# A change to a kernel

A Trainium2 kernel in raw Bass. Each change is traced through the code before it is run; then its result is given, and at the end why.

## The inputs

From the reference program:

~~~python
D_MODEL = 1024
BATCH = 1
SEQ = 512
DEPTH = 1
CHUNK = 64
EPS = 1e-6
N_BRANCH = 2
CONV_DIM = D_MODEL
CONV_WIDTH = 3
SSM_EXPAND = 2
D_SSM = SSM_EXPAND * D_MODEL
SSM_HEAD_DIM = 64
SSM_HEADS = D_SSM // SSM_HEAD_DIM
SSM_GROUPS = 8
SSM_STATE = 128
SSM_CONV_WIDTH = 4
SSM_CONV_DIM = D_SSM + 2 * SSM_GROUPS * SSM_STATE
DT_MIN = 1e-3
DT_MAX = 1e-1
D_FF = 4 * D_MODEL
N_MOD = 6
GRID_W = 64
CTX_LEN = 256
N_MIXERS = 3
D_FF_2 = 4 * D_MODEL
N_DIRS = 2
GLA_HEADS = 4
GLA_DK = D_MODEL // 2
GLA_DV = D_MODEL
GLA_HK = GLA_DK // GLA_HEADS
GLA_HV = GLA_DV // GLA_HEADS
GLA_IN = 2 * GLA_DK + 2 * GLA_DV
GLA_GATE_RANK = 16
GLA_TAU = 16.0
GLA_CHUNK = 64
MLSTM_HEADS = 4
MLSTM_INNER = 2 * D_MODEL
MLSTM_HD = MLSTM_INNER // MLSTM_HEADS
MLSTM_QKV_BLOCK = 4
MLSTM_N_BLOCKS = MLSTM_INNER // MLSTM_QKV_BLOCK
MLSTM_CONV = 4
MLSTM_CHUNK = 64
POOL_WINDOWS = (2, 4, 8, 16)
POOL_GROUP = D_MODEL // len(POOL_WINDOWS)
_drawn_inputs = setup_inputs
def setup_inputs(seed=0):
    out = dict(first_inputs(seed))
    for name, value in second_inputs(seed + 1).items():
        if name != "x":
            out[name + "_2"] = value
    return out
def setup_inputs(seed=0):
    import zlib
    import numpy as np
    out = dict(_drawn_inputs(seed))
    spreads = {}
    factors = {'ssm_conv_b': 8.0,
     'd_skip': 6.867,
     'ssm_norm_w': 3.193,
     'c_ctx_2': 3.812,
     'ada_b_2': 3.274,
     'norm1_g_2': 6.783,
     'norm2_g_2': 19.283,
     'gla_b_a_2': 5.661,
     'gla_g_head_2': 8.0,
     'final_g_2': 7.805}
    for name, (base, spread) in spreads.items():
        noise = np.random.default_rng([zlib.crc32(name.encode()), seed]).standard_normal(out[name].shape)
        drawn = base * np.exp(spread * noise) if base else spread * noise
        out[name] = jnp.asarray(drawn.astype(out[name].dtype))
    for name, factor in factors.items():
        out[name] = (out[name] * factor).astype(out[name].dtype)
    return out
~~~

## The kernel

This version passes the check below. Parts that the changes do not touch are left out, as marked.

~~~python
import concourse.bass as bass
from concourse import mybir
from contextlib import ExitStack
P = 128
D = 1024
T = 512
TC = 256
TA = T + TC
KT = D // P
SSM_GROUPS = 8
HEADS = 32
CH = 128
NCH = T // CH
NGLA = 4
GV = 256
GC = 64
TAU = 16.0
EPS = 1e-6
SLOTS = 4
# ... lines 20 to 40 left out
def phase_table():
    table, unit, used = {}, 0, [0, 0, 0, 0]
    for name, n, banks, steps in PHASES:
# ... lines 44 to 50 left out
PH = phase_table()
# ... lines 52 to 72 left out
NGCON = _at
def build(nc, xT, ctxT, units, w_dt, w_a1, w_a2, ada1, ada2, params, consts, gconsts, outT):
# ... lines 75 to 78 left out
    with ctx:
        base = (nc.sbuf_base + 31) // 32 * 32
        end = nc.sbuf_usable_end // 32 * 32
        class Region:
            def __init__(self, start, size):
                self.at, self.end = start, start + size
# ... lines 85 to 92 left out
        def sem(name):
            return ctx.enter_context(nc.semaphore(name))
# ... lines 95 to 106 left out
        whi = rings.take("whi", [P, SLOTS, KT * P], f32r)
        wlo = rings.take("wlo", [P, SLOTS, KT * P], f32r)
# ... lines 109 to 118 left out
        mg = mreg.take("mg", [P, KT, T])
# ... lines 120 to 123 left out
        NT = Region(end - 10240, 10240)
        nsq = NT.take("nsq", [P, 2, T])
        nrs = NT.take("nrs", [P, T])
        nt = NT.take("nt", [P, 2, T])
# ... lines 128 to 174 left out
        wa1 = wa.take("wa1", [P, KT * P])
# ... lines 176 to 185 left out
        gcon = gt.take("gcon", [P, NGCON])
# ... lines 187 to 194 left out
        xc = gx.take("xc", [P, KT, TC])
        vf = Region(GT, 6144).take("vf", [P, 2, TA])
        psum = [ctx.enter_context(nc.psum_tensor(f"bank{i}", [P, T], f32)) for i in range(8)]
        ident = con[:, CCOL["ident"]:CCOL["ident"] + 128]
        ones = con[:, CCOL["ones"]:CCOL["ones"] + 128]
# ... lines 200 to 202 left out
        eps = con[:, CCOL["eps"]:CCOL["eps"] + 1]
# ... lines 204 to 208 left out
        w_loaded = [sem(f"w_loaded{i}") for i in range(RAW)]
        w_hi = sem("w_hi")
        w_split = sem("w_split")
        unit_done = sem("unit_done")
        bank_free = [sem(f"bank_free{i}") for i in range(4)]
        in_ld = sem("in_ld"); slab_ld = [sem(f"slab_ld{i}") for i in range(8)]
        x_ld = sem("x_ld")
        def wait(eng, s, v):
            if isinstance(v, int) and v <= 0:
                return
            eng.wait_ge(s, v)
        def run(eng, steps, body, peel_last=False, peel_first=False):
            n = steps - (1 if peel_last else 0)
            if peel_first or n == 1:
                body(0)
            if n > 1:
                with eng.Fori(1 if peel_first else 0, n) as it:
                    body(it)
            if peel_last:
                body(steps - 1)
        def split_hi(act, ph, it, k):
            p = PH[ph]
            at = p["u0"] + k + AHEAD
            if isinstance(it, int) and at + it * p["n"] >= UNITS:
                return
            hi_part(act, at, it * (p["n"] // 4) if p["n"] % 4 == 0 else 0)
        def hi_part(act, at, quads):
            act.wait_ge(w_loaded[at % RAW], (quads * 2 + at // RAW + 1) * 16)
            wait(act, unit_done, quads * 4 + at - AHEAD)
            act.activation(whi[:, at % SLOTS, :], wraw[:, at % RAW, :], ACT.Copy).then_inc(w_hi, 1)
        def split_lo(dve, ph, it, k):
            p = PH[ph]
            at = p["u0"] + k + AHEAD
            if isinstance(it, int) and at + it * p["n"] >= UNITS:
                return
            lo_part(dve, at, it * (p["n"] // 4) if p["n"] % 4 == 0 else 0)
        def lo_part(dve, at, quads):
            dve.wait_ge(w_hi, quads * 4 + at + 1)
            dve.tensor_tensor(wlo[:, at % SLOTS, :], wraw[:, at % RAW, :],
                              whi[:, at % SLOTS, :].bitcast(f32), ALU.subtract).then_inc(w_split, 1)
        def wait_unit(eng, ph, it, k):
            p = PH[ph]
            eng.wait_ge(unit_done, it * p["n"] + p["u0"] + k + 1)
        def split_products(pe, out, hi, lo, rhs_hi, rhs_lo, first, last, tiles_ready=None):
            for k in range(KT):
                if tiles_ready is not None:
                    tiles_ready(k)
                wh, wl = hi[:, k * P:(k + 1) * P], lo[:, k * P:(k + 1) * P]
                pe.matmul(out, wh, rhs_hi(k), start=first and k == 0, stop=False)
                pe.matmul(out, wh, rhs_lo(k), start=False, stop=False)
                mm = pe.matmul(out, wl, rhs_hi(k), start=False, stop=last and k == KT - 1)
            return mm
        def pe_unit(pe, ph, it, k, rhs_hi, rhs_lo, out_i=None, first=True, last=True, tiles_ready=None):
            p = PH[ph]
            out_i = k if out_i is None else out_i
            b = p["banks"][out_i]
            pe.wait_ge(w_split, it * p["n"] + p["u0"] + k + 1)
            if first:
                wait(pe, bank_free[b], it * p["per"][b] + p["used"][b] + p["banks"][:out_i].count(b))
# ... lines 268 to 299 stand in the diff
                    pe.matmul(self.bank[:, :self.n], ones, nsq[:, j % 2, :self.n], start=j == 0,
                              stop=j == KT - 1).then_inc(norm_sem["summed"], 1)
            def dve(self, dve):
                n = self.n
# ... lines 304 to 329 stand in the diff
            return ulo[:, k, :]
        norm_a = Norm(0, 0, lambda j: x0[:, j, :], T, lambda j: g1s[:, j:j + 1], lambda j: mod[:, j:j + 1],
                      u_h, u_l, psum[6])
        S = {n: sem(n) for n in ("cact", "mod_ps", "mod_rdy", "dw_ld", "dw_hi", "dw_lo", "dt_ps", "dt_e", "dt_w", "dt_ln", "dt_ac", "dt_ea", "scr_st", "dt_tp", "dt_tok", "dt_last", "dt_lastd", "dt_done", "dt_nega", "pad0", "cv_a", "cv_d", "cv_s", "y_skip", "z_s", "e_ld0", "e_ld1", "e_ld2", "e_ld3", "e_seg", "e_exp", "eac_ld", "pe_a", "dt_dec", "m_rdy", "pe_b", "b_dve", "f_y", "f_sq", "f_pe", "f_ln", "f_rs", "f_n", "f_hi", "f_fin")}
        def pe_a(pe, g, par_, c):
            pe.wait_ge(S["cv_s"], 4 * g + 4)
            if c == 0:
                wait(pe, S["b_dve"], 4 * g)
            b = psum[4 + c % 2]
            wait(pe, S["m_rdy"], 4 * g + c - 1)
# ... lines 340 to 344 left out
        def pe_b(pe, g, par_, c):
            pe.wait_ge(S["m_rdy"], 4 * g + c + 1)
            wait(pe, S["b_dve"], 4 * g + c)
            if c == 0:
                wait(pe, S["f_ln"], g)
            s = slice(c * CH, (c + 1) * CH)
            for h in range(4):
                mm = pe.matmul(psum[6][(h % 2) * 64:(h % 2) * 64 + 64, (h // 2) * CH:(h // 2 + 1) * CH],
                               xdt[:, c % 2, h * 64:(h + 1) * 64], es[:, c, h, :], start=True, stop=True)
            if c > 0:
                for q in range(2):
                    mm = pe.matmul(psum[6][:, 256 + q * CH:256 + (q + 1) * CH], st[:, q * 128:(q + 1) * 128],
                                   bc[:, par_, 1, s], start=True, stop=True)
            if c < NCH - 1:
                mm = pe.matmul(psum[7][:, 0:256], bT[:, c % 2, :], xend[:, c % 2, :], start=True, stop=True)
            mm.then_inc(S["pe_b"], 1)
        def pe_n(pe, g):
            pe.wait_ge(S["f_sq"], g + 1)
            wait(pe, S["b_dve"], 4 * g + 4)
            for q in range(2):
                mm = pe.matmul(psum[6][:], ones, sqs[:, q, :], start=q == 0, stop=q == 1)
            mm.then_inc(S["f_pe"], 1)
# ... lines 367 to 382 left out
        def act_conv(act, g, par_, k, it, ph, ku):
            wait_unit(act, ph, it, ku)
            dst = conv_dst(par_, k)
            if k >= 2:
                wait(act, S["pe_a"], 4 * g)
                wait(act, S["y_skip"], g)
            wait(act, S["cv_d"], 4 * g + k - 1)
            ps = bank(ph, ku)
            act.activation(dst, ps[:], ACT.Identity, scale=pcd("ssm_w", 96 + 4 * g + k),
                           bias=pcd("ssm_b", 4 * g + k))
# ... lines 393 to 399 left out
        def act_slot(act, k, g, par_, prev, it, ph, ku, here):
            if 1 <= k <= 3 and here:
                act_silu(act, g, par_, k - 1)
            if k == 4 and here:
                act_silu(act, g, par_, 3)
                act.wait_ge(S["e_seg"], 4 * g + NCH - 1)
                act.activation(es[:, :NCH - 1], es[:, :NCH - 1], ACT.Exp).then_inc(S["e_exp"], 1)
            if here and k < 4:
                act_conv(act, g, par_, k, it, ph, ku)
            if here and k >= 4:
                wait_unit(act, ph, it, ku)
                wait(act, S["f_y"], g)
                act.activation(zs[:, k - 4, :], bank(ph, ku)[:], ACT.Silu).then_inc(S["z_s"], 1)
                act.drain().then_inc(freed(ph, ku), 1)
            if k == 4 and prev:
                act.wait_ge(S["f_y"], g)
                act.activation(sqs[:], ys[:, 1 - par_, :, :], ACT.Square).then_inc(S["f_sq"], 1)
# ... lines 417 to 426 left out
        def dve_taps(dve, g, par_, k):
            dve.wait_ge(S["cv_a"], 4 * g + k + 1)
            dst = conv_dst(par_, k)
            for tap in range(3):
                last = dve.scalar_tensor_tensor(dst, pads[:, k % 2, tap:tap + T], pcd("ssm_w", 32 * tap + 4 * g + k),
# ... lines 432 to 470 left out
        def dve_slot(dve, k, g, par_, prev, here):
            if prev:
# ... lines 473 to 480 left out
                if k == 4:
                    dve_b(dve, g - 1, q, 3)
                    dve.wait_ge(S["z_s"], 2 * g)
                    dve.tensor_tensor(ys[:, q, :, :], ys[:, q, :, :], zs[:], ALU.mult).then_inc(S["f_y"], 1)
            if here and k < 4:
                dve_taps(dve, g, par_, k)
            if k == 5:
                if here:
                    dve.wait_ge(S["cv_s"], 4 * g + 4)
                    for q in range(2):
                        last = dve.tensor_scalar(ys[:, par_, q, :], xs[:, q, :], pcd("d_skip", 2 * g + q), None, ALU.mult)
                    last.then_inc(S["y_skip"], 1)
# ... lines 493 to 507 left out
        def pool_group(pool, g):
            def load(c):
                wait(pool, S["pe_b"], 4 * g - 4 + c + 1)
# ... lines 511 to 513 left out
            def exponents(c):
                pool.wait_ge(S[f"e_ld{c}"], 16 * g + 16)
                pool.tensor_tensor(es[:, c, :, :], es[:, c, :, :],
                                   causal_add.unsqueeze(1).to_broadcast([P, 4, CH]), ALU.add)
# ... lines 518 to 529 left out
            wait(pool, S["b_dve"], 4 * g)
            for hh in range(2):
                for q in range(2):
                    pool.dma_start(eac[64 * hh:64 * hh + 64, q, :],
                                   scratch[1, bass.ds(4 * g + 2 * q + hh, 1), :].rearrange("a t -> (a t)").partition_broadcast(64)
                                   ).then_inc(S["eac_ld"], 16)
        norm_b = Norm(1, 1, lambda j: xr[:, j, :], T, lambda j: g1s[:, 8 + j:9 + j], lambda j: mod[:, 24 + j:25 + j],
                      u_h, u_l, psum[6])
# ... lines 538 to 544 stand in the diff
                      u_h, u_l, psum[6])
        norm_f2 = Norm(6, 5, lambda j: xr[:, j, :], T, lambda j: pc("final_2", j), None, None, None, psum[6])
        G = {n: sem(n) for n in ("xc_ld", "gcon_ld", "wa1_ld", "wa1_h", "wa1_l", "az_d", "az_a", "g_k", "v_a", "v_t", "v_d", "wa2_ld", "z_d", "exq", "za", "zl", "zb", "ex", "kd", "ktp", "ktc", "att_p", "att_d", "o_p", "st_p", "st_d", "o_sq", "o_sum", "o_ln", "o_rs", "o_n", "o_hi", "o_lo", "am0", "go_d")}
        mask = [gcon[:, GCOL[f"mask_{x}"]:GCOL[f"mask_{x}"] + P].bitcast(i32) for x in "fb"]
        reset = [gcon[:, GCOL[f"reset_{x}"]:GCOL[f"reset_{x}"] + TA] for x in "fb"]
        def prep_banks(h, d):
            return [psum[b] for b in (((4, 5), (6, 7))[d] if h == 0 else (2, 3))]
# ... lines 552 to 555 left out
        def ada_load(pool, laps, src, col0, ks, steps):
            def step(it):
                for n, k in enumerate(ks):
                    wait(pool, N2["ada_used"], it * len(ks) + (laps - 1) * ARING + n + 1)
                    pool.dma_start(aring[:, n % ARING, :], src[k * P:(k + 1) * P, bass.ds(it * 512 + col0, 512)]
                                   ).then_inc(N2[f"ada_ld{n % ARING}"], 16)
            run(pool, steps, step, peel_first=laps == 0)
        def ada_piece(dve, laps, it, ks, n, accs):
            k, per = ks[n], len(ks) // ARING
            dve.wait_ge(N2[f"ada_ld{n % ARING}"], it * (16 * per) + (laps + n // ARING + 1) * 16)
            for ccol, acc0 in accs:
                acc = aacc[:, bass.ds(it * 512 + acc0, 512)]
                w, c = aring[:, n % ARING, :], c_act[:, ccol + k:ccol + k + 1]
                if k == 0:
                    last = dve.tensor_scalar(acc, w, c, None, ALU.mult)
                else:
                    last = dve.scalar_tensor_tensor(acc, w, c, acc, ALU.mult, ALU.add)
            last.then_inc(N2["ada_used"], 1)
            dve.drain()
        def ada_pe(pe, n):
            pe.wait_ge(N2["ada_used"], ADA_PIECES[n - 1])
            wait(pe, N2["ada_mod"], n - 1)
            for j in range(32):
                mm = pe.matmul(psum[7][:, 256 + j:257 + j], aacc[:, j * P:(j + 1) * P], ones[:, 0:1], start=True, stop=True)
            mm.then_inc(N2["ada_read"], 1)
        def ada_dve(dve, n, parts):
            dve.wait_ge(N2["ada_read"], n)
# ... lines 583 to 586 left out
        def mlp_up_act(act, ph, done):
            def step(it):
                for k in range(4):
                    split_hi(act, ph, it, k)
                    wait_unit(act, ph, it, k)
                    wait(act, N2["r_q"], it * 4 + done + k - 1)
                    act.activation(r1[:, k % 2, :], bank(ph, k)[:], ACT.Relu).then_inc(N2["r_a"], 1)
                    act.drain().then_inc(freed(ph, k), 1)
                    act.activation(vhi[:, bass.ds(it * 4 + k, 1), :].rearrange("p a t -> p (a t)"), r1[:, k % 2, :],
                                   ACT.Square).then_inc(N2["r_h"], 1)
            run(act, 4, step, peel_first=done == 0)
        def mlp_up_dve(dve, ph, done, beside=lambda it, k: None):
            def step(it):
                for k in range(4):
                    split_lo(dve, ph, it, k)
                    dve.wait_ge(N2["r_a"], it * 4 + done + k + 1)
                    dve.tensor_tensor(hq[:], r1[:, k % 2, :], r1[:, k % 2, :], ALU.mult).then_inc(N2["r_q"], 1)
# ... lines 604 to 612 left out
        def mlp_down_pe(pe, ph, done, peel_last=False):
            def step(it):
                for k in range(4):
                    half = k % 2
                    pe.wait_ge(N2["r_l"], done + 8 + 8 * half)
                    pe_unit(pe, ph, it, k, lambda t: v_h(t + 8 * half), lambda t: v_l(t + 8 * half), out_i=k // 2,
                            first=half == 0, last=half == 1)
            run(pe, 4, step, peel_last)
        def mlp_down_dve(dve, ph, half_b, gate, peel_last=False, beside=lambda it, k: None):
            def step(it):
# ... lines 623 to 641 left out
        def only_hi(act, ph, peel_last=False):
            p = PH[ph]
            def step(it):
# ... lines 645 to 660 left out
        def gate_act(act, h, d):
            n = 2 * h + d
            b4, b5 = prep_banks(h, d)
            bias = pc("b_a", h + 4 * d)
# ... lines 665 to 701 left out
        def keys_pe(pe, h, d):
            pe.wait_ge(G["kd"], 2 * h + d + 1)
            for i in range(TA // P):
                b = prep_banks(h, d)[i // 4]
                mm = pe.transpose(b[:, (i % 4) * P:(i % 4 + 1) * P], ez[:, i * P:(i + 1) * P], ident)
# ... lines 707 to 715 left out
        def att_pe(pe, h):
            def scores(p):
                s = slice(p * P, (p + 1) * P)
                wait(pe, G["att_d"], h * 4 + p - 1)
                for d in range(2):
                    mm = pe.matmul(psum[p % 2][:, d * P:(d + 1) * P], ki[h % 2][:, d, s], qd[h % 2][:, d, s],
# ... lines 722 to 727 left out
            for p in range(4):
# ... lines 729 to 732 left out
                for v in range(2):
                    mm = pe.matmul(psum[6 + v][:, s], head_values(h, 2 + p, v * P, v * P + P), atts[:, p % 2, :],
# ... lines 735 to 745 left out
        def states_pe(pe, h, first, last):
            for s in range(first, last):
# ... lines 748 to 752 left out
                if i >= 4:
                    t = slice((c - 4) * GC, (c - 3) * GC)
                    for v in range(2):
                        mm = pe.matmul(psum[6 + v][:, t], gst[:, d, v * P:(v + 1) * P], qd[h % 2][:, d, t], start=False,
                                       stop=s == 23, skip_group_check=True)
                if i < 11:
                    r = slice((c % 2) * GC, (c % 2 + 1) * GC)
                    mm = pe.matmul(psum[4 + d][:, 0:GV], kdT[h % 2][r, d, c // 2, :], head_values(h, c // 2)[r, :],
# ... lines 761 to 785 left out
        def out_pe(pe, h):
            pe.wait_ge(G["o_sq"], h + 1)
            pe.wait_ge(G["att_d"], h * 4 + 4)
            for v in range(2):
                mm = pe.matmul(psum[0][:], ones, nsq[:, v, :], start=v == 0, stop=v == 1)
# ... lines 791 to 853 left out
        def both(pe, ph, k):
            p = PH[ph]
            b, s = p["banks"][k], (p["u0"] + k) % SLOTS
            pe.wait_ge(w_split, p["u0"] + k + 1)
            pe.wait_ge(bank_free[b], p["used"][b] + p["banks"][:k].count(b))
            split_products(pe, psum[b][:], whi[:, s, :], wlo[:, s, :], u_h, u_l, True, True)
            split_products(pe, psum[4 + k % 2][:, :TC], whi[:, s, :], wlo[:, s, :], lambda t: uch[:, t, :],
                           lambda t: ucl[:, t, :], True, True).then_inc(unit_done, 1)
        block = ctx.enter_context(nc.Block())
        @block.sync
        def _(sp):
# ... lines 865 to 876 left out
            with sp.Fori(1, UNITS // RAW) as i:
                for s in range(RAW):
                    sp.wait_ge(w_split, i * RAW + s - RAW + 1)
                    sp.dma_start(wraw[:, s, :], units[bass.ds(i * RAW + s, 1)].rearrange("a p n -> (a p) n")
                                 ).then_inc(w_loaded[s], 16)
            for j in range(2):
                norm_f2.ready(sp, 4 * j + 4)
# ... lines 884 to 887 left out
        def _(pool):
# ... lines 889 to 893 left out
                pool_group(pool, g)
            pool.wait_ge(S["f_fin"], SSM_GROUPS)
            k8 = list(range(KT))
            ada_load(pool, 0, ada1, 2048, k8, 8)
            norm_b.ready(pool, 8)
            ada_load(pool, 16, ada2, 0, k8[:4], 4)
            ada_load(pool, 20, ada2, 0, k8[4:], 4)
            ada_load(pool, 24, ada2, 2048, k8, 8)
            pool.wait_ge(N2["ada_read"], 3)
            pool.wait_ge(G["az_a"], 1)
            pool.memset(am[:], 0.0).then_inc(G["am0"], 1)
            def gates(h):
                wait(pool, G["z_d"], h * 2)
                for d in range(2):
                    pool.dma_start(wa2c[32 * d:32 * d + 16, :], w_a2[d, :, bass.ds(h * P, P)]).then_inc(G["wa2_ld"], 16)
            run(pool, NGLA, gates, peel_first=True)
        @block.scalar
        def _(act):
# ... lines 912 to 918 left out
            act.activation(nega[:], pc("a_log"), ACT.Exp).then_inc(S["dt_nega"], 1)
            hi_part(act, AHEAD - 1, 0)
            act.wait_ge(S["dt_ps"], 1)
            act.activation(dx[:], psum[4][:], ACT.Identity, bias=pc("dt_bias"))
# ... lines 923 to 925 left out
            act.activation(de[:], de[:], ACT.Exp, scale=-1.0).then_inc(S["dt_e"], 1)
            act.wait_ge(S["dt_w"], 1)
            act.activation(dl[:], dd[:], ACT.Ln).then_inc(S["dt_ln"], 1)
            act.wait_ge(S["dt_ac"], 1)
            act.dma_start(scratch[0], dac[0:HEADS, :]).then_inc(S["scr_st"], 16)
            act.activation(dea[:], dac[:], ACT.Exp).then_inc(S["dt_ea"], 1)
# ... lines 932 to 965 left out
            def conv(it):
                for k in range(4):
                    split_hi(act, "conv", it, k)
                    wait_unit(act, "conv", it, k)
                    if k == 0:
                        wait(act, N2["cc_x"], it)
                        act.activation(ccs[:], bank("conv", 0)[:], ACT.Copy).then_inc(N2["cc_a"], 1)
                        act.drain().then_inc(freed("conv", 0), 1)
                    if k == 3:
                        at = bass.ds(it, 1)
                        act.activation(sgs[:, at, :].rearrange("p a t -> p (a t)"), bank("conv", 3)[:], ACT.Sigmoid)
# ... lines 977 to 983 left out
            def conv_out(it):
                for k in range(4):
                    split_hi(act, "conv_out", it, k)
                    act.wait_ge(N2["co_d"], it * 4 + k + 1)
                    act.activation(uhi[:, bass.ds(it * 4 + k, 1), :], mg[:, bass.ds(it * 4 + k, 1), :],
                                   ACT.Copy).then_inc(N2["mh"], 1)
            run(act, 2, conv_out)
            only_hi(act, "w_o")
            act.wait_ge(N2["ada_used"], ADA_PIECES[0])
            norm_b.act(act, lambda e, j: e.wait_ge(N2["wo_d"], j + 1))
            mlp_up_act(act, "up1a", 0)
            only_hi(act, "down1a")
# ... lines 996 to 1008 stand in the diff
            for k in range(4):
                split_hi(act, "gla_q", 0, k)
                wait_unit(act, "gla_q", 0, k)
                act.activation(qf[:, k, :], bank("gla_q", k)[:], ACT.Copy, scale=float(P) ** -0.5)
                act.drain().then_inc(freed("gla_q", k), 1)
            act.wait_ge(G["wa1_ld"], 16)
            act.activation(wa1h[:], wa1[:], ACT.Copy).then_inc(G["wa1_h"], 1)
            act.wait_ge(G["az_d"], 1)
            act.activation(az[:, TC:], psum[4][:], ACT.Copy)
            act.activation(az[:, :TC], psum[5][:, :TC], ACT.Copy)
            act.drain().then_inc(G["az_a"], 1)
            for k in range(4):
                split_hi(act, "gla_k", 0, k)
                wait_unit(act, "gla_k", 0, k)
                act.activation(kf[:, k, TC:], bank("gla_k", k)[:], ACT.Copy)
                act.activation(kf[:, k, :TC], psum[4 + k % 2][:, :TC], ACT.Copy).then_inc(G["g_k"], 1)
                act.drain().then_inc(freed("gla_k", k), 1)
            for k in range(8):
                split_hi(act, "gla_v", 0, k)
                wait_unit(act, "gla_v", 0, k)
                wait(act, G["v_t"], k - 1)
                act.activation(vf[:, k % 2, TC:], bank("gla_v", k)[:], ACT.Copy)
# ... lines 1031 to 1033 left out
            for k in range(8):
                split_hi(act, "gla_r", 0, k)
# ... lines 1036 to 1054 left out
            norm_m.act(act, lambda e, j: e.wait_ge(G["go_d"], j + 1))
# ... lines 1056 to 1059 left out
            norm_f2.act(act, lambda e, j: e.wait_ge(N2["dn_d"], 8 + j + 1))
        @block.vector
        def _(dve):
# ... lines 1063 to 1076 left out
            dve.tensor_scalar(dd[:], de[:], 1.0, None, ALU.add).then_inc(S["dt_w"], 1)
# ... lines 1078 to 1093 left out
            dve.tensor_tensor_scan(dac[:], resets, dr[:], 0.0, ALU.mult, ALU.add).then_inc(S["dt_ac"], 1)
# ... lines 1095 to 1098 left out
            dve.tensor_tensor(endT[:], endT[:], dtT[:], ALU.mult).then_inc(S["dt_done"], 1)
# ... lines 1100 to 1127 left out
            def conv(it):
                for k in range(4):
# ... lines 1130 to 1132 left out
                    if k == 1:
                        dve.wait_ge(N2["cc_a"], it + 1)
                        wait_unit(dve, "conv", it, 1)
                        dve.tensor_tensor(ccx[:, 2:], ccs[:], bank("conv", 1)[:], ALU.mult).then_inc(N2["cc_x"], 1)
# ... lines 1137 to 1143 left out
                    if k == 2:
                        wait_unit(dve, "conv", it, 2)
                        wait(dve, N2["cc_h"], it)
                        dve.tensor_tensor(cy[:], ct[:], bank("conv", 2)[:], ALU.mult).then_inc(N2["cc_y"], 1)
# ... lines 1148 to 1159 left out
            def conv_out(it):
                for k in range(4):
# ... lines 1162 to 1167 left out
                    dve.tensor_tensor(m, m, ct[:], ALU.add).then_inc(N2["co_d"], 1)
# ... lines 1169 to 1177 left out
            dve.scalar_tensor_tensor(g1s[:, 8:16], mod[:, 32:40], 1.0, par[:, PCOL["ln2"]:PCOL["ln2"] + 8],
                                     ALU.add, ALU.mult)
            dve.wait_ge(N2["x2_ld"], 16)
            dve.drain()
            def w_o(it):
                for k in range(4):
                    at = bass.ds(it * 4 + k, 1)
                    x = xr[:, at, :].rearrange("p a t -> p (a t)")
                    split_lo(dve, "w_o", it, k)
                    wait_unit(dve, "w_o", it, k)
                    dve.scalar_tensor_tensor(x, bank("w_o", k)[:], mod[:, bass.ds(it * 4 + 16 + k, 1)], x,
                                             ALU.mult, ALU.add).then_inc(N2["wo_d"], 1)
                    dve.drain().then_inc(freed("w_o", k), 1)
            run(dve, 2, w_o)
            norm_b.dve(dve)
# ... lines 1193 to 1198 left out
            mlp_up_dve(dve, "up1a", 0, lambda it, k: ada_piece(dve, 16, it, k8[:4], k, both_c))
            mlp_down_dve(dve, "down1a", False, 0, beside=lambda it, k: ada_piece(dve, 20, it, k8[4:], k, both_c))
            b2 = PCOL["b_ada_2"]
            ada_dve(dve, 2, [(48, 0, 16, b2), (96, 16, 16, b2)])
            mlp_up_dve(dve, "up1b", 16, two_pieces(24))
            mlp_down_dve(dve, "down1b", True, 40, beside=two_pieces(32))
            ada_dve(dve, 3, [(64, 0, 32, b2 + 16)])
            for at, scale, gain in ((16, 104, "norm1"), (24, 56, "norm1"), (32, 80, "norm2")):
# ... lines 1207 to 1214 stand in the diff
            dve.wait_ge(G["wa1_h"], 1)
            dve.tensor_tensor(wa1l[:], wa1[:], wa1h[:].bitcast(f32), ALU.subtract).then_inc(G["wa1_l"], 1)
            def only_lo(ph):
                p = PH[ph]
                def step(it):
                    for k in range(p["n"]):
                        split_lo(dve, ph, it, k)
                run(dve, p["steps"], step)
            only_lo("gla_k")
            for k in range(9):
                if k < 8:
                    split_lo(dve, "gla_v", 0, k)
# ... lines 1227 to 1232 left out
            dve.wait_ge(G["gcon_ld"], 16)
            dve.wait_ge(G["am0"], 1)
            for k in range(8):
                split_lo(dve, "gla_r", 0, k)
# ... lines 1237 to 1248 left out
            def gla_o(it):
                for k in range(4):
# ... lines 1251 to 1253 left out
                    dve.scalar_tensor_tensor(x, bank("gla_o", k)[:], mod[:, bass.ds(it * 4 + 64 + k, 1)], x,
                                             ALU.mult, ALU.add).then_inc(G["go_d"], 1)
# ... lines 1256 to 1264 left out
        def _(pe):
# ... lines 1266 to 1268 left out
            for j in range(16):
                if j % 2 == 0:
                    pe.wait_ge(slab_ld[j // 2], 16)
                for k in range(KT):
                    mm = pe.matmul(psum[7][:, 256 + j:257 + j], slab[:, j // 2, k, (j % 2) * P:(j % 2 + 1) * P],
                                   c_act[:, k:k + 1], start=k == 0, stop=k == KT - 1)
            mm.then_inc(S["mod_ps"], 1)
            pe.wait_ge(S["dw_lo"], 1)
            split_products(pe, psum[4][:], dwh[:], dwl[:], u_h, u_l, True, True,
                           lambda k: norm_a.ready(pe, k + 1)).then_inc(S["dt_ps"], 1)
            def ssm(it, ph, k0, g, par_, prev):
                for k in range(6):
                    pe_unit(pe, ph, it, k0 + k, u_h, u_l)
                    if not prev and k == 0:
                        pe.wait_ge(S["dt_ac"], 1)
                        for a, src in ((0, dd), (1, dac)):
                            for c in range(NCH):
                                mm = pe.transpose(psum[5][:, a * 128 + c * 32:a * 128 + c * 32 + 32],
                                                  src[0:HEADS, c * CH:(c + 1) * CH], ident[0:HEADS, 0:HEADS])
                        mm.then_inc(S["dt_tp"], 1)
# ... lines 1289 to 1299 left out
            run(pe, 3, ssm2)
            ssm(0, "ssm7", 0, 7, 1, True)
            for k in range(8):
                pe_unit(pe, "gate_ssm", 0, k, u_h, u_l)
                if k < 6:
                    pe_slot(pe, k, 8, 0, True)
            pe.wait_ge(S["f_fin"], SSM_GROUPS)
            def ssm_out(it):
                for k in range(4):
                    half = k % 2
# ... lines 1310 to 1321 stand in the diff
            ada_pe(pe, 1)
# ... lines 1323 to 1340 stand in the diff
            split_products(pe, psum[5][:, :TC], wa1h[:], wa1l[:], lambda t: uch[:, t, :], lambda t: ucl[:, t, :],
                           True, True).then_inc(G["az_d"], 1)
            for k in range(4):
                if k == 0:
                    pe.wait_ge(G["az_a"], 1)
                wait(pe, G["g_k"], k - 1)
                both(pe, "gla_k", k)
            for k in range(9):
                if k < 8:
                    if k < 2:
                        pe.wait_ge(G["g_k"], 3 + k)
                    wait(pe, G["v_a"], k - 1)
                    both(pe, "gla_v", k)
                if k >= 1:
                    j = k - 1
                    pe.wait_ge(G["v_a"], j + 1)
                    wait(pe, G["v_d"], j)
                    for i in range(TA // P):
                        b = psum[6] if i < 4 else psum[7]
                        mm = pe.transpose(b[:, (i % 4) * P:(i % 4 + 1) * P], vf[:, j % 2, i * P:(i + 1) * P], ident)
                    mm.then_inc(G["v_t"], 1)
            pe.wait_ge(G["v_d"], 8)
            for k in range(8):
                pe_unit(pe, "gla_r", 0, k, u_h, u_l)
# ... lines 1365 to 1370 left out
                    keys_pe(pe, 0, 1)
            for b in range(4):
                pe.wait_ge(bank_free[b], PH["gla_o"]["used"][b])
            for h in range(NGLA):
                head_pe(pe, h)
            out_pe(pe, NGLA - 1)
# ... lines 1377 to 1384 stand in the diff
            norm_f2.pe(pe)
def weight_units(i):
    import numpy as np
    def unit(w, row, col):
        return w[row:row + D, col:col + P].reshape(KT, P, P).transpose(1, 0, 2).reshape(P, KT * P)
    w_in, inner = i["w_in"][0], 2048
# ... lines 1391 to 1396 left out
    out += [unit(w_in, 0, gates + D + j * P) for j in range(KT)]
    out += [unit(i["w_ssm_out"][0], h * D, j * P) for j in range(KT) for h in range(2)]
# ... lines 1399 to 1401 left out
    def mlp(up, down):
        for half in range(2):
            for j in range(16):
                yield unit(up, 0, (16 * half + j) * P)
            for j in range(KT):
                for h in range(2):
                    yield unit(down, (2 * half + h) * D, j * P)
# ... lines 1409 to 1416 left out
def packed_params(i):
# ... lines 1418 to 1422 left out
    bias = np.asarray(i["ssm_conv_b"][0])
# ... lines 1424 to 1440 left out
def constants():
# ... lines 1442 to 1444 left out
    last = np.zeros((P, P), f)
# ... lines 1446 to 1450 left out
    gcon = [np.broadcast_to((at != 0).astype(f), (P, TA)), np.broadcast_to((at != GC - 1).astype(f), (P, TA)),
            (same & (t >= s)).astype(f), (same & (t <= s)).astype(f)]
    return np.concatenate(con, axis=1), np.concatenate(gcon, axis=1)
def kernel(**inputs):
# ... lines 1455 to 1463 left out
    con, gcon = constants()
# ... lines 1465 to 1469 left out
        "w_a1": tiles(a1),
# ... lines 1471 to 1484 left out
~~~

## The check

Each version is built for the chip and then run in the instruction-level simulator with its race detector on. The run must end, and the outputs must be finite and agree with the reference within bounds. A version can fail by a data race, a semaphore race, a deadlock, NaN or inf, wrong values, a read of memory that it has not written, or a refusal by the build. The simulator fills memory that was never written with NaN and refuses most reads of bytes that still belong to an earlier tile.

## Change 1, to the kernel above

~~~diff
--- before.py
+++ after.py
@@ -268,32 +268,59 @@
             s = (p["u0"] + k) % SLOTS
             mm = split_products(pe, psum[b][:], whi[:, s, :], wlo[:, s, :], rhs_hi, rhs_lo, first, last, tiles_ready)
             mm.then_inc(unit_done, 1)
+        def pe_first_pair(pe, ph, norm, extra=None):
+            p = PH[ph]
+            outs = []
+            for u in range(2):
+                b, s = p["banks"][u], (p["u0"] + u) % SLOTS
+                pe.wait_ge(w_split, p["u0"] + u + 1)
+                wait(pe, bank_free[b], p["used"][b])
+                outs.append((psum[b], whi[:, s, :], wlo[:, s, :]))
+            if extra is not None:
+                outs[0:0] = [extra]
+            for k in range(KT):
+                norm.ready(pe, k + 1)
+                for u, (out, hi, lo) in enumerate(outs):
+                    wh, wl = hi[:, k * P:(k + 1) * P], lo[:, k * P:(k + 1) * P]
+                    pe.matmul(out[:], wh, u_h(k), start=k == 0, stop=False)
+                    pe.matmul(out[:], wh, u_l(k), start=False, stop=False)
+                    mm = pe.matmul(out[:], wl, u_h(k), start=False, stop=k == KT - 1)
+                    if k == KT - 1:
+                        mm.then_inc(unit_done, 1)
         def bank(ph, i):
             return psum[PH[ph]["banks"][i]]
         def freed(ph, i):
             return bank_free[PH[ph]["banks"][i]]
-        norm_sem = {s: sem(f"norm_{s}") for s in ("sq", "summed", "rs", "t", "hi", "u")}
+        norm_sem = {s: sem(f"norm_{s}") for s in ("sq", "summed", "rs", "twice", "t", "hi", "u")}
         class Norm:
-            def __init__(self, order, modulated, x, tok, gain, shift, hi, lo, bank):
+            def __init__(self, order, modulated, x, tok, gain, shift, hi, lo, bank, rs=None):
                 self.x, self.n, self.gain, self.shift, self.hi, self.lo, self.bank = x, tok, gain, shift, hi, lo, bank
                 self.one, self.all, self.mods = order, order * KT, modulated * KT
+                self.rs = nrs if rs is None else rs
             def ready(self, eng, tiles):
                 eng.wait_ge(norm_sem["u"], self.all + tiles)
             def act(self, act, x_ready):
-                n = self.n
                 for j in range(KT):
                     x_ready(act, j)
                     wait(act, norm_sem["summed"], self.all + j - 1)
-                    act.activation(nsq[:, j % 2, :n], self.x(j), ACT.Square).then_inc(norm_sem["sq"], 1)
+                    act.activation(nsq[:, j % 2, :self.n], self.x(j), ACT.Square).then_inc(norm_sem["sq"], 1)
                 act.wait_ge(norm_sem["summed"], self.all + KT)
-                act.activation(nrs[:, :n], self.bank[:, :n], ACT.Ln, scale=1.0 / D, bias=eps)
+                self.root(act, self.bank)
+                self.modulate(act)
+            def root(self, act, mean):
+                n = self.n
+                act.activation(self.rs[:, :n], mean[:, :n], ACT.Ln, scale=1.0 / D, bias=eps)
                 act.drain()
-                act.activation(nrs[:, :n], nrs[:, :n], ACT.Exp, scale=-0.5).then_inc(norm_sem["rs"], 1)
-                if self.hi is not None:
-                    for j in range(KT):
-                        act.wait_ge(norm_sem["t"], self.mods + j + 1)
-                        act.activation(self.hi(j), nt[:, j % 2, :n], ACT.Identity,
-                                       scale=self.gain(j), bias=self.shift(j)).then_inc(norm_sem["hi"], 1)
+                act.activation(self.rs[:, :n], self.rs[:, :n], ACT.Exp, scale=-0.5).then_inc(norm_sem["rs"], 1)
+            def modulate(self, act):
+                for j in range(KT if self.hi is not None else 0):
+                    act.wait_ge(norm_sem["t"], self.mods + j + 1)
+                    if j >= 2:
+                        self.ready(act, j - 1)
+                    for dst in (self.hi(j), nsq[:, j % 2, :self.n]):
+                        last = act.activation(dst, nt[:, j % 2, :self.n], ACT.Identity, scale=self.gain(j),
+                                              bias=self.shift(j))
+                    last.then_inc(norm_sem["hi"], 1)
             def pe(self, pe):
                 for j in range(KT):
                     pe.wait_ge(norm_sem["sq"], self.all + j + 1)
@@ -304,26 +331,44 @@
                 dve.wait_ge(norm_sem["rs"], self.one + 1)
                 if self.hi is None:
                     for j in range(KT):
-                        dve.scalar_tensor_tensor(self.x(j), self.x(j), self.gain(j), nrs[:, :n],
+                        dve.scalar_tensor_tensor(self.x(j), self.x(j), self.gain(j), self.rs[:, :n],
                                                  ALU.mult, ALU.mult).then_inc(norm_sem["u"], 1)
                     dve.drain()
                     return
                 def scaled(j):
-                    dve.tensor_tensor(nt[:, j % 2, :n], self.x(j), nrs[:, :n], ALU.mult).then_inc(norm_sem["t"], 1)
-                    dve.drain()
-                    dve.tensor_scalar(nsq[:, j % 2, :n], nt[:, j % 2, :n], self.gain(j), self.shift(j),
-                                      ALU.mult, ALU.add)
-                    dve.drain()
+                    dve.tensor_tensor(nt[:, j % 2, :n], self.x(j), self.rs[:, :n], ALU.mult).then_inc(norm_sem["t"], 1)
                 scaled(0)
+                scaled(1)
                 for j in range(KT):
-                    if j >= 1:
-                        dve.wait_ge(norm_sem["hi"], self.mods + j)
-                    if j + 1 < KT:
-                        scaled(j + 1)
                     dve.wait_ge(norm_sem["hi"], self.mods + j + 1)
                     dve.tensor_tensor(self.lo(j), nsq[:, j % 2, :n], self.hi(j).bitcast(f32),
                                       ALU.subtract).then_inc(norm_sem["u"], 1)
-                    dve.drain()
+                    if j + 2 < KT:
+                        scaled(j + 2)
+                dve.drain()
+        def double_act(act, f, g, x_ready):
+            for j in range(KT):
+                x_ready(act, j)
+                act.wait_ge(norm_sem["summed"], f.all + 2 * j)
+                act.activation(nsq[:, 0, :], f.x(j), ACT.Square).then_inc(norm_sem["sq"], 1)
+                act.activation(nsq[:, 1, :], f.x(j), ACT.Square, scale=f.gain(j)).then_inc(norm_sem["sq"], 1)
+            act.wait_ge(norm_sem["summed"], f.all + 2 * KT)
+            f.root(act, f.bank)
+            act.wait_ge(norm_sem["twice"], 1)
+            g.root(act, g.rs)
+            g.modulate(act)
+        def double_pe(pe, f, g):
+            for j in range(KT):
+                for i, b in ((0, f.bank), (1, g.bank)):
+                    pe.wait_ge(norm_sem["sq"], f.all + 2 * j + i + 1)
+                    pe.matmul(b[:], ones, nsq[:, i, :], start=j == 0, stop=j == KT - 1).then_inc(norm_sem["summed"], 1)
+        def double_dve(dve, f, g):
+            dve.wait_ge(norm_sem["rs"], f.one + 1)
+            dve.tensor_tensor(g.rs[:], g.bank[:], f.rs[:], ALU.mult)
+            dve.drain()
+            dve.tensor_tensor(g.rs[:], g.rs[:], f.rs[:], ALU.mult).then_inc(norm_sem["twice"], 1)
+            f.dve(dve)
+            g.dve(dve)
         def u_h(k):
             return uhi[:, k, :]
         def u_l(k):
@@ -538,7 +583,7 @@
         norm_f1 = Norm(2, 2, lambda j: xr[:, j, :], T, lambda j: pc("final_norm", j), None, None, None, psum[6])
         N2 = {n: sem(n) for n in ("x2_ld", "cc_a", "cc_x", "cc_y", "cc_h", "cc_l", "cg_a", "co_d", "mh", "ml", "wo_d", "ada_ld0", "ada_ld1", "ada_ld2", "ada_ld3", "ada_used", "ada_read", "ada_mod", "r_a", "r_q", "r_h", "r_l", "dn_d", "out_st")}
         norm_g = Norm(3, 2, lambda j: xr[:, j, :], T, lambda j: g1s[:, 24 + j:25 + j], lambda j: mod[:, 48 + j:49 + j],
-                      u_h, u_l, psum[6])
+                      u_h, u_l, psum[5], rs=mg[:, 0, :])
         norm_c = Norm(4, 3, lambda j: xc[:, j, :], TC, lambda j: g1s[:, 16 + j:17 + j], lambda j: mod[:, 96 + j:97 + j],
                       lambda j: uch[:, j, :], lambda j: ucl[:, j, :], psum[7])
         norm_m = Norm(5, 4, lambda j: xr[:, j, :], T, lambda j: g1s[:, 32 + j:33 + j], lambda j: mod[:, 72 + j:73 + j],
@@ -996,13 +1041,12 @@
             mlp_up_act(act, "up1b", 16)
             only_hi(act, "down1b")
             act.wait_ge(N2["ada_used"], ADA_PIECES[2])
-            norm_f1.act(act, lambda e, j: e.wait_ge(N2["dn_d"], j + 1))
+            double_act(act, norm_f1, norm_g, lambda e, j: e.wait_ge(N2["dn_d"], j + 1))
             act.wait_ge(N2["ada_read"], 3)
             act.wait_ge(N2["dn_d"], 8)
             act.dma_start(xc[:], ctxT.rearrange("(k p) t -> p k t", p=P)).then_inc(G["xc_ld"], 16)
             act.dma_start(gcon[:], gconsts).then_inc(G["gcon_ld"], 16)
             act.dma_start(wa1[:], w_a1).then_inc(G["wa1_ld"], 16)
-            norm_g.act(act, lambda e, j: norm_f1.ready(e, j + 1))
             norm_g.ready(act, 8)
             act.wait_ge(G["xc_ld"], 16)
             norm_c.act(act, lambda e, j: None)
@@ -1207,8 +1251,7 @@
                 dve.scalar_tensor_tensor(g1s[:, at:at + 8], mod[:, scale:scale + 8], 1.0,
                                          par[:, PCOL[gain]:PCOL[gain] + 8], ALU.add, ALU.mult)
             dve.drain()
-            norm_f1.dve(dve)
-            norm_g.dve(dve)
+            double_dve(dve, norm_f1, norm_g)
             norm_c.dve(dve)
             for k in range(4):
                 split_lo(dve, "gla_q", 0, k)
@@ -1310,12 +1353,15 @@
                     pe_unit(pe, "ssm_out", it, k, lambda t: v_h(t + 8 * half), lambda t: v_l(t + 8 * half),
                             out_i=k // 2, first=half == 0, last=half == 1)
             run(pe, 4, ssm_out)
-            def plain(ph, hi, lo):
+            def plain(ph, hi, lo, norm=None):
                 p = PH[ph]
                 def step(it):
-                    for k in range(p["n"]):
+                    first = norm is not None and isinstance(it, int)
+                    if first:
+                        pe_first_pair(pe, ph, norm)
+                    for k in range(2 if first else 0, p["n"]):
                         pe_unit(pe, ph, it, k, hi, lo)
-                run(pe, p["steps"], step)
+                run(pe, p["steps"], step, peel_first=norm is not None)
             plain("conv", u_h, u_l)
             pe.wait_ge(N2["cc_l"], 8)
             plain("conv_out", v_h, v_l)
@@ -1323,18 +1369,15 @@
             pe.wait_ge(N2["ml"], 8)
             plain("w_o", u_h, u_l)
             norm_b.pe(pe)
-            norm_b.ready(pe, 8)
-            plain("up1a", u_h, u_l)
+            plain("up1a", u_h, u_l, norm_b)
             mlp_down_pe(pe, "down1a", 0)
             ada_pe(pe, 2)
             plain("up1b", u_h, u_l)
             mlp_down_pe(pe, "down1b", 16)
             ada_pe(pe, 3)
-            norm_f1.pe(pe)
-            norm_g.pe(pe)
+            double_pe(pe, norm_f1, norm_g)
+            plain("gla_q", u_h, u_l, norm_g)
             norm_c.pe(pe)
-            norm_g.ready(pe, 8)
-            plain("gla_q", u_h, u_l)
             norm_c.ready(pe, 8)
             pe.wait_ge(G["wa1_l"], 1)
             split_products(pe, psum[4][:], wa1h[:], wa1l[:], u_h, u_l, True, True)
@@ -1377,8 +1420,7 @@
             pe.wait_ge(G["o_lo"], NGLA)
             plain("gla_o", u_h, u_l)
             norm_m.pe(pe)
-            norm_m.ready(pe, 8)
-            plain("up2a", u_h, u_l)
+            plain("up2a", u_h, u_l, norm_m)
             mlp_down_pe(pe, "down2a", 32)
             plain("up2b", u_h, u_l)
             mlp_down_pe(pe, "down2b", 48)
~~~

### Trace

1. Hunks in order.
- `pe_first_pair` is new. It interleaves the first two units of a phase per k tile, using `w_split`, `bank_free`, `norm_sem["u"]` and `unit_done`.
- `Norm` gains `rs` and is split into `root` and `modulate`. ACT now writes both `self.hi(j)` and `nsq[:, j % 2]`. A semaphore `twice` is added.
- `Norm.dve` drops the `tensor_scalar` and runs `scaled` two tiles ahead.
- `double_act`, `double_pe` and `double_dve` merge `norm_f1` and `norm_g`.
- `norm_g` moves to bank `psum[5]`, with `rs=mg[:, 0, :]`.
- The ACT program calls `double_act` and drops `norm_g.act`. The DVE program calls `double_dve`.
- `plain` takes a `norm` and peels its first trip.
- On PE, `up1a`, `gla_q` and `up2a` use the new form, and `plain("gla_q", ...)` moves ahead of `norm_c.pe(pe)`.

2. `modulate` against `dve`: can ACT overwrite `nsq` before DVE has read it? For j=0 and 1 the previous readers are the ones-matmuls, and ACT has already waited for every `summed`. For j=2, `self.ready(act, 1)` needs `u >= all+1`, so the lo of tile 0 is finished. For j=7, `ready(act, 6)` covers tile 5, the previous tenant of slot 1. Closed.

3. Can DVE overwrite `nt` too early? `scaled(j + 2)` follows `wait_ge(hi, mods+j+1)`. That count comes from the second activation, the last of the two reads of `nt[:, j % 2]`. At j=5, `scaled(7)` runs; at j=6 and 7 nothing is added, giving 8 increments of `t`. No tile is read by DVE from its own undrained write inside the loop, because lo reads only ACT's results. DVE raises `u` and `t`, and ACT raises `hi`, each in order.

4. Counts in the double norm. `f.all` is 16 and `g.all` is 24. PE raises `summed` sixteen times, 16 to 32, and ACT waits for `f.all + 16 = 32`. `sq` goes from 16 to 32 the same way. `rs` becomes 3 at `f.root` and 4 at `g.root`; DVE waits 3 in `double_dve` and `f.dve`, then 4 in `g.dve`. `u` becomes 24 after `f.dve` and 32 after `g.dve`. `norm_c` with order 4 starts at 32. All agree.

5. Values: is the second mean right? Bank 5 holds the sum of `(gain*x)^2`; DVE multiplies it twice by `f.rs`, with a drain between, so it equals the sum of squares of the normalised x. `g.root` then applies 1/D and eps. `twice` orders DVE's write of `g.rs` before ACT's Ln. `f.dve` ends in a drain before `scaled(0)` reads the new x. VectorE's `g.bank` read takes a single PSUM input, which the Trainium skill's PSUM page permits. Sound.

6. Storage under `mg[:, 0, :]`: `mg` was last read by `conv_out` in the printed lines. What shares its region is in lines left out. DVE's last read of `g.rs` raises `t` to its final value, and `modulate` waits for that before the ACT DMAs are issued, so those three loads cannot meet it.

7. `pe_first_pair` in `up1a`: it waits `w_split >= u0+1` and `u0+2`, and increments `unit_done` once per unit at k=7, u=0 then u=1. Both units' stationary slots differ modulo 4 and their banks differ provided the phase's first two entries do; that table is left out. The peeled trip is `it = 0`, followed by `Fori(1, 4)`. Consistent.

8. The moved `gla_q`: do its four units have split weights when PE reaches them? First, the value of `AHEAD`, which is not printed. `hi_part` writes slot `at % SLOTS` after `wait(act, unit_done, quads * 4 + at - AHEAD)`. The slot's previous tenant is unit `at-4`, whose completion means `unit_done >= at-3`. For the passing version to protect that slot, `AHEAD` is at most 3.

9. Which units are split by then? `only_hi(act, "down1b")` is the last splitting phase before the norms. With `gla_q` starting at U, its final call is for unit U-1 and produces unit U-1+3 = U+2. So `w_split` can reach U+3 and no more. Unit U+3 is split in `split_hi(act, "gla_q", 0, 0)` on ACT and the matching `split_lo` on DVE.

10. Where do those calls stand? ACT: `double_act`, three DMA starts, `norm_g.ready(act, 8)`, the `xc_ld` wait, `norm_c.act(...)`, and only then the loop with `split_hi(act, "gla_q", 0, k)`. DVE: `double_dve`, `norm_c.dve(dve)`, then `split_lo(dve, "gla_q", 0, k)`. No splitting occurs inside the norm methods.

11. PE's order is now `double_pe`, `plain("gla_q", u_h, u_l, norm_g)`, `norm_c.pe(pe)`. For `gla_q`, n is 4, as the four-entry ACT and DVE loops show. The pair covers k=0 and 1; the loop `range(2, 4)` calls `pe_unit` for k=2 and 3. At k=2 the wait is `w_split >= U+3`, met. At k=3 it is `w_split >= U+4`, which needs unit U+3.

12. Does ACT get through `norm_c.act` without PE? `norm_c.all` is 32. At j=0 it waits `summed >= 31` and at j=1 `>= 32`, both met. At j=2 it waits `>= 33`. The 33rd `summed` is the first matmul of `norm_c.pe`, which sits behind the PE wait of step 11. ACT stops at j=2, before any `gla_q` split. DVE stops in `norm_c.dve` on `rs >= 5`, which ACT raises only after all `summed`.

13. The ring is closed: PE unit 3 waits for ACT's and DVE's split, ACT waits for PE's `norm_c` sums, and DVE waits for ACT. No other printed line raises `w_split` or `summed` there. A smaller `AHEAD` would stop PE at an earlier unit. Before the change, `norm_c.pe` preceded `gla_q`, which kept this open. `up1a` and `up2a` have no second norm between the pair and the splits, so they are free of it.

14. Forecast: the values, counts and buffer reuse of the merged norm hold, while the moved `gla_q` should stop PE, ACT and DVE on every schedule. A hang is expected first, ahead of any possible fault in the unseen aliasing of `mg`.

Verdict before the run: it deadlocks (chance of passing: 4 in 100).

### Result

The version deadlocked.

~~~text
DeadlockException: Deadlock detected!
simulate(): machine quiescent with 26 timeline(s) still parked — deadlock:
  core 0 I-10748: parked on SemWait { wait: SyncWait { sync_type: semaphore, id: 103, ant_name: Some("w_split"), wait_mode: sem_ge_reg, wait_value: None, wait_reg: Some("SP_tmp_158") }, receive_overhead_ns: 0 }
  core 0 I-1964: parked on SemWait { wait: SyncWait { sync_type: semaphore, id: 120, ant_name: Some("norm_summed"), wait_mode: sem_ge_imm, wait_value: Some(33), wait_reg: None }, receive_overhead_ns: 8 }
  core 0 I-4656: parked on SemWait { wait: SyncWait { sync_type: semaphore, id: 121, ant_name: Some("norm_rs"), wait_mode: sem_ge_imm, wait_value: Some(5), wait_reg: None }, receive_overhead_ns: 7 }
[cut]
~~~

## Trying a fix

Steps 11 to 13 found it: `norm_summed` 33 is ACT inside `norm_c.act`, `norm_rs` 5 is DVE in `norm_c.dve`, both behind PE's `gla_q` units. Running `norm_c.pe` between the pair and units 2 and 3 keeps the overlap and breaks the ring.

~~~diff
--- before.py
+++ after.py
@@ -1377,6 +1377,8 @@
             ada_pe(pe, 3)
             double_pe(pe, norm_f1, norm_g)
-            plain("gla_q", u_h, u_l, norm_g)
+            pe_first_pair(pe, "gla_q", norm_g)
             norm_c.pe(pe)
+            for k in range(2, 4):
+                pe_unit(pe, "gla_q", 0, k, u_h, u_l)
             norm_c.ready(pe, 8)
             pe.wait_ge(G["wa1_l"], 1)
~~~

The pair needs only two split units, which the phase before supplies if `AHEAD` is at least 2. PE then gives `norm_c` its sums, ACT and DVE reach the `gla_q` splits, and units 2 and 3 follow. Counts of `unit_done`, `summed` and `bank_free` stay as they were. What remains is a fault hidden until now, chiefly whatever shares storage with `mg[:, 0, :]` or uses `psum[5]` in left-out lines. Chance of passing: 84 in 100.

The patched version passed the check.

The pass confirms that `norm_c.pe` between the pair and units 2 and 3 opens the ring in the simulator; the patched version was not run on a chip. It cures the fault, giving up only the place of units 2 and 3 ahead of `norm_c`'s sums. The `AHEAD` and storage remarks before the run rest on left-out lines. Issuing `gla_q`'s first split before `norm_c` on ACT and DVE is another likely place if `AHEAD` is 3, untested; a smaller `AHEAD` would need more of the splits there.

## Why change 1 failed

The rule comes from the code: each engine's program runs in order, so a wait on PE must not stand ahead of the work that another engine needs before it can satisfy that wait. Before the change, `norm_c.pe` preceded all of `gla_q`, which protected these lines. A chip would hang too: the Trainium skill's page on debugging hangs lists unsatisfiable waits as a cause.

The trace in hindsight. Steps 10 to 13 decided it, and they hold. Step 8 infers only that the unprinted `AHEAD` is at most 3, and steps 9 and 11 use 3: stopping at unit 3 assumes that value, while step 13 covers smaller ones, and the message as printed does not show PE's wait, so the exact unit is unproved. Step 7 leaves the phase's banks to left-out lines, and step 6 leaves `mg`'s neighbours. The patched version keeps `pe_first_pair` and `rs=mg[:, 0, :]` and passes, which clears both in the simulator only. The possible second fault of step 14 did not appear there.

To carry over. When a phase's matmuls are moved ahead of a norm on PE, check whether the weight splits feeding each later unit also precede that norm on ACT and DVE, since the norm there waits for PE's sums. If they do not, keep the units that need them behind the norm on PE, or put those splits ahead of the norm on both ACT and DVE.
